# A change to a kernel

A Trainium2 kernel in raw Bass. Each change is traced through the code before it is run; then its result is given, and at the end why.

## The inputs

From the reference program:

~~~python
D_MODEL = 1024
BATCH = 1
SEQ = 512
DEPTH = 1
D_RNN = D_MODEL
RG_HEADS = 4
RG_BLOCK = D_RNN // RG_HEADS
RG_C = 8.0
CONV4_WIDTH = 4
D_CONV = D_MODEL
CONV3_WIDTH = 3
D_FF = ((8 * D_MODEL + 3 * 256 - 1) // (3 * 256)) * 256
PLE_DIM = 256
EPS = 1e-6
IN_SPLITS = (D_RNN, D_RNN, D_CONV, D_CONV, D_CONV, D_MODEL, D_MODEL)
W_IN = sum(IN_SPLITS)
IN_OFFSETS = tuple(int(v) for v in np.cumsum(IN_SPLITS)[:-1])
NEG_INF = -1e30
FORCE_SCORE = 1e9
ROPE_THETA = 500000.0
Q_BLOCK = 128
A_HEADS = 8
A_KV_HEADS = 2
A_HEAD_DIM = 64
A_ROPE_DIM = A_HEAD_DIM // 4
CMP_LEN = 32
CMP_STRIDE = 16
CMP_HIDDEN = 256
SLC_LEN = 64
SLC_TOPK = 16
WINDOW = 512
A_WIDTH = A_HEADS * A_HEAD_DIM
A_KV_WIDTH = A_KV_HEADS * A_HEAD_DIM
B_HEADS = 8
Q_LORA = 256
KV_LORA = 128
B_NOPE = 64
B_ROPE = 32
B_V = 64
B_QK = B_NOPE + B_ROPE
B_WIDTH = B_HEADS * B_V
MIX_WIDTH = A_WIDTH + B_WIDTH
IN_WIDTH = sum(IN_SIZES)
P_HEADS = 8
N_KEYS = 128
N_EXPERTS = N_KEYS * N_KEYS
P_KEY_DIM = 256
P_TOPK = 16
def setup_inputs(seed=0):
    out = dict(first_inputs(seed))
    for name, value in second_inputs(seed + 1).items():
        if name != "x":
            out[name + "_2"] = value
    return out
def setup_inputs(seed=0):
    import zlib
    import numpy as np
    out = dict(_drawn_inputs(seed))
    spreads = {}
    factors = {'b_rg_r': 8.0,
     'b_rg_i': 8.0,
     'g_ple': 6.576,
     'norm1_gain_2': 3.051,
     'nsa_q_gain_2': 8.0,
     'nsa_kc_gain_2': 8.0,
     'nsa_ks_gain_2': 8.0,
     'nsa_kw_gain_2': 8.0,
     'mla_q_lora_gain_2': 5.869,
     'mla_kv_lora_gain_2': 5.195,
     'mla_q_gain_2': 6.182,
     'mla_k_gain_2': 5.782,
     'out_gain_a_2': 5.44,
     'out_gain_b_2': 5.339,
     'norm2_gain_2': 8.0,
     'peer_w_q_2': 5.312,
     'peer_sub_keys_2': 5.328,
     'peer_u_2': 5.869,
     'peer_v_2': 5.294}
    for name, (base, spread) in spreads.items():
        noise = np.random.default_rng([zlib.crc32(name.encode()), seed]).standard_normal(out[name].shape)
        drawn = base * np.exp(spread * noise) if base else spread * noise
        out[name] = __import__('jax').numpy.asarray(drawn.astype(out[name].dtype))
    for name, factor in factors.items():
        out[name] = (out[name] * factor).astype(out[name].dtype)
    return out
~~~

## The kernel

This version passes the check below. Parts that the changes do not touch are left out, as marked.

~~~python
from contextlib import ExitStack
import numpy as np
import concourse.bass as bass
from concourse import mybir
ALU = mybir.AluOpType
ACT = mybir.ActivationFunctionType
F32 = mybir.dt.float32
BF16 = mybir.dt.bfloat16
F16 = mybir.dt.float16
F32R = mybir.dt.float32r
AX_X = mybir.AxisListType.X
P = 128
T = 512
D = 1024
DC = D // P
# ... lines 16 to 20 left out
A_H, A_G, A_D = 8, 2, 64
A_R = A_H // A_G
A_ROT = 16
CMP_LEN, CMP_STRIDE = 32, 16
N_CMP = (T - CMP_LEN) // CMP_STRIDE + 1
B_H, B_NOPE, B_ROPE, B_V = 8, 64, 32, 64
B_QK = B_NOPE + B_ROPE
Q_LORA = 256
TT = T // P
# ... lines 30 to 33 left out
E_H, E_K, N_KEYS = 8, 16, 128
# ... lines 35 to 39 left out
PICKS = E_H * E_K
# ... lines 41 to 44 left out
ROW_SLOTS = 8
# ... lines 46 to 57 left out
X_LOADS = 4
RING = 4
UNIT = FC // 2 * P
PAR = {}
def _columns():
    at = 0
# ... lines 64 to 72 left out
U_OUT = U_BLOCK + HEADS_RG * 16
U_FF = U_OUT + DC
FH = FC // 2
U_DOWN = U_FF + 2 * FH
# ... lines 77 to 79 left out
U_GATE = U_PLE + 2
U_END1 = U_GATE + DC
U_IN2 = U_END1
U_TOK = U_IN2 + 14
# ... lines 84 to 87 left out
U_OUT2 = U_CMP2 + 1
# ... lines 89 to 93 left out
def _cst():
    at = 0
    for name, n in (("ones", P), ("ident", P), ("blk", P), ("rot_a", P), ("rot_b", P), ("heads4", 4), ("causal", P),
# ... lines 97 to 99 left out
    return at
N_CST = _cst()
N_SPLIT = U_TOK + 2
# ... lines 103 to 111 stand in the diff
Z_UNIT = [0, 1, 2, 3, 4, 5, 8, 9, 10, 11, 12, 13, 14, 15]
Z_SPLIT = {"rx": 0, "ry": 1, "cb": 2, "cc": 3, "cx": 4, "gr": 5, "gc": 6}
RG_UNIT = 6
# ... lines 115 to 119 left out
OUT_AT = {o: n for n, o in enumerate(OUTPUTS)}
SQUARES = [("in", 0), ("in", 1), ("in", 2), ("in", 3)] + [("in", IN_K + k) for k in range(2)] + \
          [("in", IN_Q + r) for r in range(A_R)] + [("qn", j) for j in range(4)] + [("qr", j) for j in range(2)] + \
# ... lines 123 to 141 left out
class Order:
    def __init__(self, eng, sem):
        self.eng, self.sem, self.base, self.n, self.per = eng, sem, 0, 0, 0
    def __call__(self, ins):
        ins.then_inc(self.sem, 1)
        self.n += 1
        self.eng.wait_ge(self.sem, self.base + self.n)
    def enter(self, i, per):
        self.start, self.per = self.base + self.n, per
        self.base, self.n = i * per + self.start, 0
    def leave(self, passes):
        assert self.n == self.per, self.n
        self.base, self.n = self.start + passes * self.per, 0
def build(nc, xT_in, par_in, pT_in, cst_in, stream, pos_in, u_in, v_in, rows_in, out, dense, gelu):
    with ExitStack() as ctx:
        def sb(name, shape, dt=F32, c=ctx):
            return c.enter_context(nc.sbuf_tensor(name, shape, dt))
        def sem(name):
            return ctx.enter_context(nc.semaphore(name))
        ps = ctx.enter_context(nc.psum_tensor("ps", [P, 8, T], F32))
# ... lines 162 to 164 left out
        ones = cst[:, 0:P]
        x = sb("x", [P, DC, T])
        rstd = sb("rstd", [P, T])
        zero = sb("zero", [P, 1])
        rn = sb("rn", [P, 2, TT])
# ... lines 170 to 174 left out
        with ExitStack() as brief:
            il1 = sb("il1", [P, 2, T], F32R, c=brief)
        hnt = sb("hnt", [P, 2, T])
        spl = sb("spl", [P, 2, 2, SPLIT], F32R)
        lat = ExitStack()
        mqk = sb("mqk", [B_QK, 2 * B_H, T], c=lat)
        lat.close()
# ... lines 182 to 187 stand in the diff
        mixl = sb("mixl", [P, DC, T], F32R, c=mix)
        mix.close()
        merged = sb("merged", [P, DC, T], c=one)
        pw = merged
        mix = ExitStack()
# ... lines 193 to 212 left out
        third = ExitStack()
# ... lines 214 to 216 left out
        w3 = sb("w3", [P, 2, D], F32R, c=rg)
        rg.close()
        acth = sb("acth", [P, FH, T], F32R, c=one)
        actl = sb("actl", [P, FH, T], F32R, c=one)
        sg = sb("sg", [P, 2, T], c=one)
# ... lines 222 to 227 stand in the diff
        kcn = sb("kcn", [P, 1, A_G * N_CMP], c=two)
        vct = sb("vct", [P, A_G, A_D], c=two)
        vtok = sb("vtok", [P, TT, VW], c=two)
# ... lines 231 to 236 stand in the diff
        kcd = sb("kcd", [P, 4, T], c=pre)
        blk = sb("blk", [P, 2, CMP_LEN // 2, A_G * N_CMP], c=pre)
        with ExitStack() as brief:
            sq3 = sb("sq3", [P, 6, T], F32, c=brief)
# ... lines 241 to 245 left out
        sqc = sb("sqc", [A_D, A_G * N_CMP], c=pre)
        sb("sqc_end", [P, 32], c=pre)
        with ExitStack() as brief:
            il2 = sb("il2", [P, 2, T], F32R, c=brief)
        mqr = sb("mqr", [P, 2, T], c=pre)
        rt = sb("rt", [P, 2, 2, T], c=pre)
        ih = sb("ih", [P, DC, T], F32R, c=pre)
        pre.close()
# ... lines 254 to 263 stand in the diff
        gst = sb("gst", [P, 4, TD], c=ex)
        queries = ExitStack()
        qp = sb("qp", [P, 2 * E_H, T], c=queries)
        queries.close()
        rare = sb("rare", [P, ROW_SLOTS, D], c=ex)
        ch = ExitStack()
        raw = ExitStack()
        hu = sb("hu", [P, DC, T], F32R, c=raw)
# ... lines 272 to 319 left out
        cast_done, cast_used, kr_copied, mid_ready = sem("cast_done"), sem("cast_used"), sem("kr_copied"), sem("mid_ready")
        rope_ang, rope_ready = sem("rope_ang"), sem("rope_ready")
        at_s, at_max, at_exp, at_scale, at_t, at_ev, at_pv, at_out = (
            sem(f"at_{v}") for v in ("scores", "max", "exp", "scale", "transposed", "evacuated", "pv", "out"))
# ... lines 324 to 331 left out
        wt_high, wt_low = sem("wt_high"), sem("wt_low")
# ... lines 333 to 339 left out
        unit_done = sem("unit_done")
# ... lines 341 to 345 left out
        row_cast, row_ready, raw_high, raw_low = sem("row_cast"), sem("row_ready"), sem("raw_high"), sem("raw_low")
        gate_scaled, ff_root, gate_root, gate_mul = sem("gate_scaled"), sem("ff_root"), sem("gate_root"), sem("gate_mul")
# ... lines 348 to 359 stand in the diff
        xt_done, place_ready, dot_done = (sem(v) for v in ("xt_done", "place_ready", "dot_done"))
        acc_done, dots_gelu, rare_share = (sem(v) for v in ("acc_done", "dots_gelu", "rare_share"))
        u_row = [sem(f"u_row{k}") for k in range(ROW_SLOTS)]
        v_row = [sem(f"v_row{k}") for k in range(ROW_SLOTS)]
        def pc(name, n=1, at=0):
            return par[:, PAR[name] + at:PAR[name] + at + n]
        def cc(name, rows=P):
            a, b = CST[name]
            return cst[0:rows, a:b]
        GROUPS = [(g, b, r) for r in range(A_R) for g in range(A_G) for b in ("slc", "win", "cmp")] + \
                 [(h % 2, "mla", h) for h in range(B_H)]
# ... lines 371 to 376 stand in the diff
            g, kind, at = GROUPS[n]
            col = (R_MQ + at * TT if kind == "mla" else R_Q + (at * A_G + g) * TT) + qt
# ... lines 379 to 383 left out
        def parts_of(u):
            if u == U_IN2 + 2:
                return hh[:, 0:4, :].rearrange("p (a k) t -> p a (k t)", a=2)
            if u >= U_TOK:
                rows = (hl, hh)[u - U_TOK][:, :, :].rearrange("p c t -> p (c t)")
# ... lines 389 to 392 left out
        def _(sp_):
            sp_.dma_start(par[:, :], par_in).then_inc(loaded, 16)
            for k in range(X_LOADS):
                part = slice(k * DC // X_LOADS, (k + 1) * DC // X_LOADS)
                sp_.dma_start(x[:, part, :], xT_in[:, part, :]).then_inc(x_loaded[k], 16)
                if k == 0:
                    sp_.dma_start(cst[:, :], cst_in).then_inc(loaded, 16)
            for s in range(RING):
                sp_.dma_start(ring[:, s, 0:D], stream[s, :, 0:D]).then_inc(w_ready[s], 16)
            def unit_load(i, s, n):
                sp_.wait_ge(unit_done, i * RING + (s + 1))
                sp_.dma_start(ring[:, s, 0:n], stream[bass.ds(i * RING + (RING + s), 1), :, 0:n]
                              .rearrange("a p n -> p (a n)")).then_inc(w_ready[s], 16)
            with sp_.Fori(0, U_FF // RING) as i:
                for s in range(RING):
                    unit_load(i, s, D)
            sp_.dma_start(pT[:, :, :], pT_in).then_inc(p_loaded, 16)
            sp_.dma_start(posi[:, :], pos_in).then_inc(p_loaded, 16)
            with sp_.Fori(U_FF // RING, U_PLE // RING) as i:
                for s in range(RING):
# ... lines 413 to 419 stand in the diff
                sp_.wait_ge(lo_done, i * RING + (j + 1))
                unit = u_in[bass.ds(i * RING + j, 1), :, :]
                sp_.dma_start(ring[:, j, 0:D], unit.rearrange("a p n -> p (a n)")).then_inc(w_ready[j], 16)
            def v_load(i, j):
                sp_.wait_ge(lo_done, i * RING + (N_KEYS + j + 1))
                unit = v_in[bass.ds(i * RING + j, 1), :, :]
                sp_.dma_start(ring[:, j, 0:D], unit.rearrange("a p n -> p (a n)")).then_inc(w_ready[j], 16)
            def save(i, j):
                sp_.wait_ge(gelu_done, i * 4 + (4 + j + 1))
                sp_.dma_start(gelu[:, bass.ds(i * 4 + j, 1), :], gst[:, j:j + 1, :]).then_inc(gelu_saved[j], 16)
# ... lines 430 to 434 left out
            def store(i, k):
                sp_.wait_ge(gx_evac, i * 16 + (SPREAD_BANKS + 8 * (k + 1)))
                sp_.dma_start(dense[:, :, bass.ds(i * 2 + k, 1), :].rearrange("p q b n -> p q (b n)"),
                              stage[:, k, :, :].rearrange("p (q a) t -> p q (a t)", a=QUAD)).then_inc(g_stored[k], 16)
            def quad(i, s):
                sp_.dma_start(gl[:, s, :, :], gelu[:, bass.ds(i * 16 + s * QUAD, QUAD), :]).then_inc(quad_ready[s], 16)
                sp_.dma_start(gw[:, s, :, :], dense[:, bass.ds(i * 4 + s, 1), :, :].rearrange("p q b n -> p (q b) n"))\
                    .then_inc(quad_ready[s], 16)
            for j in range(RING):
                sp_.wait_ge(unit_done, U_EXP - RING + j + 1)
# ... lines 445 to 461 left out
            for i in range(U_PLAIN // 4 + 2 + SLABS, N_KEYS // 4):
                for j in range(RING):
                    u_load(i, j)
                    save_late(i, j)
                    if N_KEYS - 4 * i - j in (5, 3, 1):
                        if early == 0:
                            for k in range(2):
                                sp_.wait_ge(g_stored[k], 16 + 16 * ((SLABS + 1 - k) // 2))
                            for k in range(4):
                                sp_.wait_ge(gelu_saved[k], 16 + 16 * 4)
# ... lines 472 to 478 left out
            for j in range(4):
                sp_.wait_ge(gelu_saved[j], 16 + 16 * (N_KEYS // 4))
            for i in range(1, N_KEYS // 4):
# ... lines 482 to 484 left out
                if q < N_QUADS:
                    if q >= 4:
                        sp_.wait_ge(wl_ready, (q - 4) * QUAD + QUAD)
                    quad(q // 4, q % 4)
            for c in range(DC):
                sp_.wait_ge(y_add, c + 1)
                sp_.dma_start(out[:, (c + 4) % DC, :], x[:, (c + 4) % DC, :]).then_inc(out_done, 16)
            sp_.wait_ge(out_done, 16 * DC)
        @block.tensor
        def _(pe):
# ... lines 495 to 498 left out
            def split_products(bank, w, k0, kn, n, high, low, first, last, ready=None):
                for k in range(kn):
                    if ready is not None:
                        pe.wait_ge(ready[0], ready[1] + k + 1)
                    for part, rhs in ((0, high), (0, low), (1, high)):
                        m = pe.matmul(ps[:, bank, :], w[:, part, k0 + k * n:k0 + k * n + P], rhs(k),
                                      start=first and k == 0 and part == 0 and rhs is high,
                                      stop=last and k == kn - 1 and part == 1)
                return m
            def x_chunk(bank, u, i=None, per=0, ready=None, at=0, w=None, rows=(hh, hl)):
# ... lines 509 to 519 stand in the diff
                for t in range(TT):
                    m = pe.matmul(ps[:, 7, t:t + 1], rows[:, t * P:(t + 1) * P], ones[:, 0:1], start=True, stop=True)
                m.then_inc(col_used, 1)
            def row(n):
                at = COLUMNS.index(n)
                pe.wait_ge(col_inverse, at + 1)
                for t in range(TT):
# ... lines 527 to 537 stand in the diff
                        pe.wait_ge(z_evac, HEADS_RG * 14 + c + 4)
                    else:
                        pe.wait_ge(x_add, X_BASE[U_OUT] + c + 1)
                    pe.wait_ge(wt_low, U_OUT + c + 1)
                return split_products(3 + c % 4, w4[:, :, :] if c == 2 else spl[:, c % 2, :, :], k0 * P, k1 - k0, P, lambda k: mixh[(k0 + k) // 4][:, (k0 + k) % 4, :],
                                      lambda k: mixl[:, k0 + k, :], k0 == 0, k1 == DC, ready)
            def feed(c, u, i=None):
                j = c % 2
                pe.wait_ge(gate_scaled, i * 2 + (c + 1) if i is not None else c + 1)
                x_chunk(2 * j, u, i, 4, (raw_low, 0) if c == 0 else None).then_inc(unit_done, 1)
# ... lines 548 to 550 left out
                x_chunk(2 * j + 1, u + 1, i, 4).then_inc(unit_done, 1)
            def down(half, base, c, i=None):
                at = 0 if i is None else i * 4
                pe.wait_ge(x_add, at + (X_BASE[U_DOWN] + half * DC + c + 1))
                pe.wait_ge(wt_low, at + (base + c + 1))
                if c == 0:
                    split_products(3, spl[:, 0, :, :], 0, FH - 1, P, lambda k: acth[:, k, :], lambda k: actl[:, k, :],
                                   True, False)
                    pe.wait_ge(ff_act, 2 + (half + 1) * FH)
# ... lines 560 to 564 left out
                m.then_inc(unit_done, 1)
# ... lines 566 to 568 left out
            def recurrence(i):
                for g in range(2):
                    w = need(RG_UNIT + g, i, 16)
                    for o in range(2):
# ... lines 573 to 578 left out
                        m.then_inc(unit_done if o else rg_ready, 1)
            def head(i, k0):
                for k in range(k0, len(Z_ORDER)):
# ... lines 582 to 587 left out
                    x_chunk(k % Z_BANKS, Z_UNIT[k], i, 16, w=w).then_inc(unit_done, 1)
            pe.wait_ge(z_evac, 2)
            for k in range(DC):
                pe.wait_ge(hl_ready, k + 1)
                for u in range(2):
                    if k == 0:
                        pe.wait_ge(wt_low, u + 1)
# ... lines 595 to 825 left out
            pe.matmul(ps[0:A_G * N_CMP, 3, S_KC:S_KC + 1], sqc[:, :], cst[0:A_D, 0:1], start=True, stop=True).then_inc(sum_done, 1)
# ... lines 827 to 832 left out
            pe.matmul(ps[:, 6 + n % 2, 0:A_G * N_CMP], rr[0:A_G * N_CMP, R_KC:R_KC + 1].to_broadcast([A_G * N_CMP, P]),
                      cst[0:A_G * N_CMP, CST["ident"][0]:CST["ident"][0] + A_G * N_CMP], start=True, stop=True).then_inc(cast_done, 1)
            def scores(n, qt):
# ... lines 836 to 838 left out
                if n:
                    pe.wait_ge(at_exp, (n - 1) * TT + qt + 1)
# ... lines 841 to 850 left out
                m.then_inc(at_s, 1)
# ... lines 852 to 860 left out
            def output(n, kt):
# ... lines 862 to 864 left out
                if kt == 0:
                    pe.wait_ge(at_ev, (n + 1) * TT)
                    if head >= 2:
                        pe.wait_ge(at_out, head - 1)
# ... lines 869 to 880 left out
                if kind == "cmp" or kt == TT - 1:
                    m.then_inc(at_pv, 1)
# ... lines 883 to 899 stand in the diff
                    col = t * E_H + h
                    m = pe.matmul(ps[:, 6, col:col + 1], qs[:, 2 * h % 4, t * P:(t + 1) * P], ones[:, 0:1],
                                  start=True, stop=True)
                m.then_inc(qs_used, 1)
            for c in range(2 * E_H):
                if c >= 4:
                    pe.wait_ge(qp_evac, 2 * (c - 3))
                x_chunk(c % 4, c, ready=(raw_low, 2 * DC) if c == 0 else None, at=N_SPLIT + DC, rows=(hu, lu)).then_inc(unit_done, 1)
                if c == 0:
                    added_column(7)
                elif c == 1:
# ... lines 911 to 928 left out
            pe.sem_inc(unit_done, 2)
# ... lines 930 to 999 left out
            for j in range(4):
                v_unit(0, j, first=j == 0)
# ... lines 1002 to 1006 left out
        @block.scalar
        def _(eng):
# ... lines 1009 to 1023 stand in the diff
                    eng.wait_ge(col_add, at + c - SQ_RING)
                dst = (sq7 if n == 7 else sq1)[:, (c - 1) % SQ_RING, :] if c else ps[:, 7, :]
                eng.activation(dst, x[:, c, :], ACT.Square).then_inc(col_sq, 1)
            def column_root(n):
                at = COLUMNS.index(n)
                eng.wait_ge(col_used, at + 1)
                eng.activation(rn[:, 0, :], ps[:, 7, 0:TT], ACT.Sqrt, scale=1.0 / D, bias=pc("eps")).then_inc(col_root, 1)
            def row_copy(n):
                eng.wait_ge(row_cast, COLUMNS.index(n) + 1)
                eng.activation(rstd[:, :], ps[:, 7, :], ACT.Copy).then_inc(row_ready, 1)
            def raw_parts(n, added, g, high):
                for c in range(DC):
                    eng.wait_ge(x_add, added + c + 1)
                    eng.activation(high[:, c, :], x[:, c, :], ACT.Copy, scale=pc(g, at=c)).then_inc(raw_high, 1)
# ... lines 1038 to 1044 left out
            eng.activation(sp[:, 1, :], sp[:, 0, :], ACT.Exp, scale=-1.0).then_inc(sp_exp, 1)
# ... lines 1046 to 1053 left out
            def z(i, k, func, dst, **kw):
                eng.wait_ge(unit_done, i * 16 + (Z_UNIT[k] + 1))
                eng.activation(dst, ps[:, k % Z_BANKS, :], func, **kw).then_inc(z_evac, 1)
            def mix_parts(n, ready):
                eng.wait_ge(chunk_done, ready)
                eng.activation(mixh[n // 4][:, n % 4, :], merged[:, n, :], ACT.Copy).then_inc(mix_high, 1)
            def head(i, first=False):
                for k, (name, a) in enumerate(Z_ORDER):
                    if k == 6:
                        for g, (dst, b) in enumerate(((r_g, "b_r"), (i_g, "b_i"))):
                            for o in range(2):
                                if o:
                                    eng.wait_ge(unit_done, i * 16 + (RG_UNIT + g + 1))
# ... lines 1067 to 1147 left out
            for o, (kind, j) in enumerate(OUTPUTS):
# ... lines 1149 to 1154 left out
                elif kind == "in":
# ... lines 1156 to 1166 left out
                    if j == IN_KR:
                        eng.wait_ge(with_eps, 1)
                        eng.activation(rr[:, R_CQ:R_CKV + TT], rr[:, R_CQ:R_CKV + TT], ACT.Sqrt).then_inc(root_done, 1)
                    elif j == IN_Q:
                        eng.wait_ge(with_eps, 2)
                        keys = rr[:, R_K:R_K + 2 * A_G * TT]
                        eng.activation(keys, keys, ACT.Sqrt).then_inc(root_done, 1)
# ... lines 1174 to 1179 left out
                elif kind in ("qn", "kn"):
                    for a in range(2):
                        rows = slice(a * B_NOPE, (a + 1) * B_NOPE)
                        eng.activation(mqk[0:B_NOPE, (kind == "kn") * B_H + 2 * j + a, :], b[rows, :], ACT.Copy,
                                       scale=gain("mla_gain", 2 * (kind == "kn"), rows))
# ... lines 1185 to 1188 left out
                elif kind == "vm":
                    eng.activation(vm[:, j, :], b, ACT.Copy).then_inc(in_evac, 1)
                    if j == 2:
                        eng.wait_ge(mla_sums, 1)
                        eng.activation(rr[:, R_Q:R_Q + 2 * A_R * TT], rr[:, R_Q:R_Q + 2 * A_R * TT], ACT.Sqrt)
                        root(rr[:, R_MQ:R_MQ + 2 * B_H * TT], rr[:, R_MQ:R_MQ + 2 * B_H * TT], B_QK).then_inc(root_done, 1)
                elif kind == "cmp":
                    eng.activation(hid[:, j // 2, j % 2, :], b[:, 0:A_G * N_CMP], ACT.Gelu_apprx_tanh).then_inc(in_evac, 1)
                elif kind == "kc":
                    eng.activation(kcn[:, 0, :], b[:, 0:A_G * N_CMP], ACT.Copy, scale=gain("kc_gain"))
                    eng.activation(sqc[:, :], b[0:A_D, 0:A_G * N_CMP], ACT.Square).then_inc(in_evac, 1)
# ... lines 1200 to 1204 left out
            eng.activation(rr[0:A_G * N_CMP, R_KC:R_KC + 1], ps[0:A_G * N_CMP, 3, S_KC:S_KC + 1], ACT.Sqrt, scale=1.0 / A_D,
                           bias=par[0:A_G * N_CMP, PAR["eps"]:PAR["eps"] + 1]).then_inc(root_done, 1)
            def probs(n, qt):
                nk = keys_of(n, qt)
                eng.wait_ge(at_max, n * TT + qt + 1)
                if n >= 2:
                    eng.wait_ge(at_t, (n - 2) * TT + qt + 1)
                eng.activation(pr[:, n % 2, qt, 0:nk], ps[:, qt, 0:nk], ACT.Exp, bias=st[:, n % 2, qt, 3:4], scale=root_of(n, qt),
                               accum_out=st[:, n % 2, qt, 1:2]).then_inc(at_exp, 1)
            def turned(n, qt):
                eng.wait_ge(at_t, n * TT + qt + 1)
                if n >= 2:
                    eng.wait_ge(at_pv, n - 1)
# ... lines 1218 to 1224 stand in the diff
                    if 1 <= n <= GN:
                        turned(n - 1, qt)
                if n - 2 in HEAD_LAST:
                    head = HEAD_LAST.index(n - 2)
                    rows = slice(head % 2 * A_D, (head % 2 + 1) * A_D)
# ... lines 1230 to 1244 stand in the diff
                if c == 2:
                    row_copy(7)
                elif 3 <= c < 3 + DC // 2:
                    high_of(7, 2 * (c - 3))
                    high_of(7, 2 * (c - 3) + 1)
                eng.wait_ge(unit_done, U_WQ + c + 1)
                eng.activation(qp[:, c, :], ps[:, c % 4, :], ACT.Copy).then_inc(qp_evac, 1)
                if c >= 4:
                    eng.wait_ge(qs_used, c // 2 - 1)
                eng.activation(qs[:, c % 4, :], ps[:, c % 4, :], ACT.Square).then_inc(qp_evac, 1)
            def high(e, j):
                eng.wait_ge(w_ready[j % RING], e * (16 // RING) + (16 * (U_EXP // RING + 1) - j % RING * (16 // RING)))
                eng.wait_ge(e_done, e + 1)
                eng.activation(spl[:, j % 2, 0, 0:D], ring[:, j % RING, 0:D], ACT.Copy).then_inc(hi_done, 1)
            eng.sem_inc(e_done, 2)
            eng.wait_ge(unit_done, U_KEYS)
# ... lines 1261 to 1267 left out
            for t in TILE_ORDER:
                for b in range(4):
                    eng.wait_ge(sk_done, n + 1)
                    for j in range(2):
                        h = 2 * b + j
                        eng.activation(s_sb[:, t, 2 * h:2 * h + 2, :].rearrange("p a n -> p (a n)"),
                                       ps[:, n % 4, j * 256:(j + 1) * 256], ACT.Copy,
                                       scale=ssq[:, 0, t * E_H + h:t * E_H + h + 1]).then_inc(sk_evac, 1)
# ... lines 1276 to 1290 left out
            def w_high(i, k):
                eng.wait_ge(mul_done, i * 8 + (k // 2 + 1))
                eng.activation(wsp[:, k % 2, 0, 0:TD], gl[:, k // QUAD, k % QUAD, :], ACT.Copy).then_inc(wh_ready, 1)
# ... lines 1294 to 1335 left out
        def _(dve):
# ... lines 1337 to 1362 left out
            def add_square(n, c):
                rows = sq7 if n == 7 else sq1
# ... lines 1365 to 1403 left out
                step(dve.tensor_tensor(prod[:, a, 2:], zb["cc"][:, a, :], zb["cx"][:, a, :], ALU.mult))
                step(dve.tensor_scalar(zb["cc"][:, a, :], prod[:, a, 0:T], pd("conv3_w", c), None, ALU.mult))
# ... lines 1406 to 1463 left out
            def residual(u, c):
                dve.wait_ge(unit_done, u + c + 1)
                dve.tensor_tensor(x[:, c, :], x[:, c, :], ps[:, 3 + c % 4, :], ALU.add).then_inc(x_add, 1)
# ... lines 1467 to 1522 left out
            def in_squares(c):
# ... lines 1524 to 1526 left out
                for k in range(2):
                    total = ps[:, 7 - k, :]
# ... lines 1529 to 1560 left out
            step(dve.tensor_copy(identb[:, :], cc("ident")))
# ... lines 1562 to 1629 left out
            for s in range(2):
                dve.wait_ge(in_evac, OUT_AT["qr", s] + 1)
                a, b = halves_of(f"qr{s}", mqr[:, s, :], 2)
                for j in range(4):
                    part = slice(j * B_ROPE, (j + 1) * B_ROPE)
# ... lines 1635 to 1666 left out
            dve.wait_ge(cast_done, 4 + B_H)
            for g in range(A_G):
                lo, part = slice(g * A_D, (g + 1) * A_D), slice(g * N_CMP, (g + 1) * N_CMP)
                o = dve.tensor_tensor(kcz[lo, g, :], kcn[lo, 0, part], ps[lo, 6 + (3 + B_H) % 2, part], ALU.mult)
            o.then_inc(mid_ready, 1)
            def tops(n, qt):
                dve.wait_ge(at_s, n * TT + qt + 1)
# ... lines 1674 to 1677 left out
                dve.tensor_tensor(s_[:, 3:4], s_[:, 0:1], root_of(n, qt), ALU.mult).then_inc(at_max, 1)
            def shares(n, qt):
                g, kind, at = GROUPS[n]
                p_, s_ = pr[:, n % 2, qt, 0:keys_of(n, qt)], st[:, n % 2, qt, :]
                dve.wait_ge(at_exp, n * TT + qt + 1)
                if kind == "cmp" and qt == 0:
                    step(dve.tensor_scalar(s_[:, 1:2], s_[:, 1:2], 1e-20, None, ALU.max))
                step(dve.reciprocal(s_[:, 2:3], s_[:, 1:2]))
                if kind == "mla":
                    o = dve.tensor_scalar(p_, p_, s_[:, 2:3], None, ALU.mult)
                else:
                    col = 2 * P + (g * A_R + at) * 3 + ("cmp", "slc", "win").index(kind)
# ... lines 1690 to 1712 stand in the diff
            column_inverse(7)
            root, squared = rn[:, 0, :], rn[:, 1, :]
            dve.wait_ge(col_inverse, len(COLUMNS))
# ... lines 1716 to 1722 left out
            every_head = lambda z: z.unsqueeze(2).to_broadcast([P, TT, E_H])
# ... lines 1724 to 1728 left out
            def top16(lists, between=None):
                for half in range(2):
                    part = slice(8 * half, 8 * half + 8)
# ... lines 1732 to 1743 left out
            def dot(s, i=None):
                row = s % ROW_SLOTS
                count = 16 * (s // ROW_SLOTS + 1)
                dve.wait_ge(u_row[row], count if i is None else i * 16 + count)
# ... lines 1748 to 1846 left out
            first, left = last + 1, PICKS - s
# ... lines 1848 to 1859 left out
            def low(i, k):
# ... lines 1861 to 1886 left out
            for c in range(DC):
                dve.wait_ge(y_part, c + 1)
                xs = x[:, (c + 4) % DC, :]
                dve.tensor_tensor(xs, xs, ps[:, (c + 4) % DC, :], ALU.add).then_inc(y_add, 1)
        @block.gpsimd
        def _(pool):
            pool.iota(iota[:, :, :], pattern=[[1, N_KEYS], [0, 2]], base=0, channel_multiplier=0,
                      allow_small_or_imprecise_dtypes=True).then_inc(iota_ready, 1)
            def unit_parts(j, count, n=D, w=None):
                w = spl[:, j % 2, :, :] if w is None else w
                pool.tensor_copy(w[:, 0, 0:n], ring[:, j, 0:n]).then_inc(wt_high, 1)
                pool.wait_ge(wt_high, count)
                pool.tensor_tensor(w[:, 1, 0:n], ring[:, j, 0:n], w[:, 0, 0:n].bitcast(F32), ALU.subtract).then_inc(wt_low, 1)
            pool.memset(zero[:, :], 0.0).then_inc(zero_ready, 1)
            pool.wait_ge(zero_ready, 1)
            for j in range(RING):
                pool.wait_ge(w_ready[j], 16)
                if j == 3:
                    pool.wait_ge(unit_done, 2)
# ... lines 1906 to 1908 left out
            def single(u, n=D, free=None):
                pool.wait_ge(w_ready[u % RING], 16 * (u // RING + 1))
                pool.wait_ge(unit_done, u - 1 if free is None else free)
                unit_parts(u % RING, u + 1, n, parts_of(u))
            def whole(count):
                pool.wait_ge(wt_low, count)
                pool.sem_inc(wt_high, 1)
                pool.sem_inc(wt_low, 1)
# ... lines 1917 to 1932 left out
            for u in range(U_GATE, U_TOK):
                if u == U_IN2 + 2:
                    single(u, free=U_IN2)
                elif u in (U_GATE, U_GATE + 1, U_IN2 + 4):
# ... lines 1937 to 1941 left out
            pool.wait_ge(unit_done, N_SPLIT)
            pool.wait_ge(turn_ready, 1)
# ... lines 1944 to 1953 stand in the diff
                pool.tensor_tensor(spl[:, j % 2, 1, 0:D], ring[:, j, 0:D], spl[:, j % 2, 0, 0:D].bitcast(F32),
                                   ALU.subtract).then_inc(lo_done, 1)
# ... lines 1956 to 1987 left out
X_BASE = {U_OUT: 0, U_DOWN: 4 + DC, U_GATE: 8 + 3 * DC, U_OUT2: 8 + 4 * DC}
# ... lines 1989 to 2007 left out
def _constants():
    c = np.zeros((P, N_CST), np.float32)
    put = lambda name, v: c.__setitem__((slice(None), slice(*CST[name])), v)
    row = np.arange(P)
# ... lines 2012 to 2056 left out
    at = np.cumsum((0, 512, 128, 128, 128, 128, 128, 128, 24, Q_LORA, 128, B_ROPE))
# ... lines 2058 to 2119 left out
~~~

## The check

Each version is built for the chip and then run in the instruction-level simulator with its race detector on. The run must end, and the outputs must be finite and agree with the reference within bounds. A version can fail by a data race, a semaphore race, a deadlock, NaN or inf, wrong values, a read of memory that it has not written, or a refusal by the build. The simulator fills memory that was never written with NaN and refuses most reads of bytes that still belong to an earlier tile.

## Change 1, to the kernel above

~~~diff
--- before.py
+++ after.py
@@ -103,9 +103,7 @@
 SPLIT = UNIT
 PARTED = [0, 7]
 COLUMNS = [0, 1, 2, 7]
-ROWS = {5: 4, 6: 4}
-SQ_AT = {5: 0, 6: 4}
-HN_AT = {0: 0, 5: DC, 6: DC + 4, 7: 2 * DC}
+HN_AT = {0: 0, 7: DC}
 SQ_RING = 4
 Z_ORDER = [("rx", 0), ("rx", 1), ("ry", 0), ("cb", 0), ("cc", 0), ("cx", 0),
            ("gr", 0), ("gc", 0), ("ry", 1), ("cb", 1), ("cc", 1), ("cx", 1), ("gr", 1), ("gc", 1)]
@@ -182,6 +180,8 @@
         hh = sb("hh", [P, DC, T], F32R)
         hl = sb("hl", [P, DC, T], F32R)
         both = ExitStack()
+        with ExitStack() as brief:
+            w5 = sb("w5", [P, 2, D], F32R, c=brief)
         rope = sb("rope", [P, 4, T], c=both)
         one = ExitStack()
         mix = ExitStack()
@@ -222,6 +222,8 @@
         sq1 = sb("sq1", [P, DC, T], c=one)
         one.close()
         two = ExitStack()
+        with ExitStack() as brief:
+            oah = sb("oah", [P, 4, T], F32R, c=brief)
         qk = sb("qk", [P, A_R + 2, T], c=two)
         rr = sb("rr", [P, R_CQ2 + TT], c=two)
         cols = sb("cols", [P, 6, TT], c=two)
@@ -231,6 +233,8 @@
         with ExitStack() as brief:
             il0 = sb("il0", [P, 4, T], F32R, c=brief)
         vm = sb("vm", [P, TT, B_H * B_V], c=two)
+        with ExitStack() as brief:
+            oal = sb("oal", [P, 4, T], F32R, c=brief)
         kz = sb("kz", [P, 2 * A_G, T], c=two)
         kcz = sb("kcz", [P, A_G, N_CMP], c=two)
         pre = ExitStack()
@@ -254,10 +258,12 @@
         il = [part[:, k, :] for part, n in ((il0, 4), (il1, 2), (il2, 2)) for k in range(n)]
         mean_in, mean_both, eps_both, both_sq = (cols[:, k, :] for k in range(4))
         pr = sb("pr", [P, 2, TT, T], c=two)
-        sq2 = pr[:, :, :, :].rearrange("p a b t -> p (a b) t")
         pt = sb("pt", [P, 2, TT, T], c=two)
         st = sb("st", [P, 2, TT, 4], c=two)
         oall = sb("oall", [P, DC, T], c=two)
+        w7 = sb("w7", [P, 2, D], F32R, c=two)
+        sqo = sb("sqo", [P, 3, T], c=two)
+        out_w = [spl[:, 0, :, :], spl[:, 1, :, :], w5[:, :, :], w7[:, :, :]]
         two.close()
         both.close()
         ex = ExitStack()
@@ -348,12 +354,14 @@
         in_high, in_low, in_sq, in_add = sem("in_high"), sem("in_low"), sem("in_sq"), sem("in_add")
         in_cols, in_means, in_roots, in_inverse = sem("in_cols"), sem("in_means"), sem("in_roots"), sem("in_inverse")
         in_rows, x_scaled, with_eps = sem("in_rows"), sem("x_scaled"), sem("with_eps")
-        sq_ready, ss_ready, rms_ready, hn_ready = sem("sq_ready"), sem("ss_ready"), sem("rms_ready"), sem("hn_ready")
+        hn_ready = sem("hn_ready")
+        o_sum, o_col, o_root, o_inverse, o_row, o_ready, pool_order = (
+            sem(v) for v in ("o_sum", "o_col", "o_root", "o_inverse", "o_row", "o_ready", "pool_order"))
         z_evac, xc_ready, rg_ready, rg_evac = sem("z_evac"), sem("xc_ready"), sem("rg_ready"), sem("rg_evac")
         th_ready, m2_ready, mlt_ready, a_ready = sem("th_ready"), sem("m2_ready"), sem("mlt_ready"), sem("a_ready")
         chunk_done, sp_exp, sp_ready, sp_abs = sem("chunk_done"), sem("sp_exp"), sem("sp_ready"), sem("sp_abs")
         silu_done, ff_act, ff_mul, ff_high = sem("silu_done"), sem("ff_act"), sem("ff_mul"), sem("ff_high")
-        mix_high, mix_low, out_high, out_low = sem("mix_high"), sem("mix_low"), sem("out_high"), sem("out_low")
+        mix_high, mix_low = sem("mix_high"), sem("mix_low")
         x_add = sem("x_add")
         ple_evac, gate_done = sem("ple_evac"), sem("gate_done")
         out_done = sem("out_done")
@@ -371,6 +379,7 @@
         GN = len(GROUPS)
         HEAD_LAST = [n for n, (g, kind, at) in enumerate(GROUPS) if kind in ("cmp", "mla")]
         HEAD_OF = [sum(last < n for last in HEAD_LAST) for n in range(GN)]
+        COLUMN_A, ROW_A = 27, 29
         def keys_of(n, qt):
             return N_CMP if GROUPS[n][1] == "cmp" else (qt + 1) * P
         def root_of(n, qt):
@@ -413,7 +422,10 @@
                     unit_load(i, s, UNIT)
             for u in range(U_PLE + RING, N_UNITS):
                 n = 4 * VW if U_TOK <= u < N_SPLIT else D
-                sp_.wait_ge(unit_done, u - RING + 1)
+                if U_OUT2 <= u - RING < U_OUT2 + 4:
+                    sp_.wait_ge(wt_low, N_SPLIT + u - RING - U_OUT2 + 1)
+                else:
+                    sp_.wait_ge(unit_done, u - RING + 1)
                 sp_.dma_start(ring[:, u % RING, 0:n], stream[u, :, 0:n]).then_inc(w_ready[u % RING], 16)
             sp_.sem_inc(lo_done, RING)
             def u_load(i, j):
@@ -509,11 +521,6 @@
                 pe.wait_ge(wt_low, at + u + 1 if i is None else i * per + (u + 1))
                 return split_products(bank, spl[:, u % 2, :, :] if w is None else w, 0, DC, P, lambda k: rows[0][:, k, :],
                                       lambda k: rows[1][:, k, :], True, True, ready)
-            def norm(n):
-                for c in range(ROWS[n]):
-                    pe.wait_ge(sq_ready, SQ_AT[n] + c + 1)
-                    m = pe.matmul(ps[:, 7, :], ones, sq2[:, c, :], start=c == 0, stop=c == ROWS[n] - 1)
-                m.then_inc(ss_ready, 1)
             def added_column(n):
                 pe.wait_ge(col_add, (COLUMNS.index(n) + 1) * (DC - 1))
                 rows = (sq7 if n == 7 else sq1)[:, SQ_RING, :]
@@ -527,11 +534,6 @@
                     m = pe.matmul(ps[:, 7, t * P:(t + 1) * P], rn[:, 0, t:t + 1].to_broadcast([P, P]), cc("ident"),
                                   start=True, stop=True)
                 m.then_inc(row_cast, 1)
-            def residual(u, c, at, ready=None):
-                pe.wait_ge(x_add, X_BASE[u] + c + 1)
-                pe.wait_ge(wt_low, at + c + 1)
-                split_products(3 + c % 4, spl[:, c % 2, :, :], 0, DC, P, lambda k: hh[:, k, :], lambda k: hl[:, k, :],
-                               True, True, ready).then_inc(unit_done, 1)
             def mixed(c, k0, k1, ready=None):
                 if k0 == 0:
                     if c < 4:
@@ -883,17 +885,58 @@
             pe.wait_ge(mid_ready, 1)
             for qt in range(TT):
                 scores(0, qt)
+            def o_column(rows):
+                for t in range(TT):
+                    m = pe.matmul(ps[:, 0, P + t:P + t + 1], sqo[:, rows, t * P:(t + 1) * P], ones[:, 0:1], start=True, stop=True)
+                m.then_inc(o_col, 1)
+            def o_rows(parts, at=0):
+                for t, part in enumerate(parts, at):
+                    m = pe.matmul(part, rn[:, 0, t:t + 1].to_broadcast([P, P]), cc("ident"), start=True, stop=True)
+                m.then_inc(o_row, 1)
             for u in range(GN * TT + TT + 1):
+                if u == COLUMN_A * TT:
+                    pe.wait_ge(o_sum, 1)
+                    pe.wait_ge(at_exp, u + 1)
+                    o_column(0)
+                elif u == ROW_A * TT:
+                    pe.wait_ge(o_inverse, 1)
+                    pe.wait_ge(at_exp, u + 1)
+                    o_rows([ps[:, 0, (t + 1) * P:(t + 2) * P] for t in range(TT - 1)])
+                elif u == ROW_A * TT + 1:
+                    pe.wait_ge(at_exp, u + 1)
+                    o_rows([ps[:, 1, 2 * P:3 * P]], TT - 1)
                 if u + TT < GN * TT:
                     scores(u // TT + 1, u % TT)
                 if u > TT:
                     output((u - TT - 1) // TT, (u - TT - 1) % TT)
                 if u < GN * TT:
                     turn(u // TT, u % TT)
-            norm(5)
-            norm(6)
-            for c in range(DC):
-                residual(U_OUT2, c, N_SPLIT, (out_low, 0) if c == 0 else None)
+            def half_products(c, half):
+                high, low = ((oah, oal), (hh, hl))[half]
+                at = 4 * half
+                ready = None if c else (mix_low, DC + at)
+                return split_products(3 + c % 4, out_w[c if c < 4 else c % 2], at * P, 4, P, lambda k: high[:, at + k, :],
+                                      lambda k: low[:, at + k, :], half == 0, half == 1, ready)
+            def first_half(c):
+                pe.wait_ge(x_add, X_BASE[U_OUT2] + c + 1)
+                pe.wait_ge(wt_low, N_SPLIT + c + 1)
+                half_products(c, 0)
+            for c in range(4):
+                if c == 3:
+                    pe.wait_ge(at_out, A_H + B_H - 1)
+                first_half(c)
+                if c == 0:
+                    pe.wait_ge(o_sum, 3)
+                    o_column(1)
+                elif c == 1:
+                    pe.wait_ge(o_inverse, 2)
+                    pe.wait_ge(at_out, A_H + B_H)
+                    o_rows([ps[:, 7, t * P:(t + 1) * P] for t in range(TT)])
+            for c in range(4):
+                half_products(c, 1).then_inc(unit_done, 1)
+            for c in range(4, DC):
+                first_half(c)
+                half_products(c, 1).then_inc(unit_done, 1)
             def head_sum(h):
                 pe.wait_ge(qs_sum, h + 1)
                 for t in range(TT):
@@ -1009,15 +1052,6 @@
             def high_of(n, c):
                 eng.wait_ge(hn_ready, HN_AT[n] + c + 1)
                 eng.activation(hh[:, c, :], hnt[:, c % 2, :], ACT.Copy).then_inc(hh_ready, 1)
-            def squares(n, src, at=0):
-                for c in range(ROWS[n]):
-                    if n > 5:
-                        eng.wait_ge(ss_ready, n - 5)
-                    eng.activation(sq2[:, c, :], src[:, at + c, :], ACT.Square).then_inc(sq_ready, 1)
-            def rms(n, width=D):
-                eng.wait_ge(ss_ready, n - 4)
-                eng.wait_ge(hn_ready, HN_AT[n])
-                eng.activation(rstd[:, :], ps[:, 7, :], ACT.Sqrt, scale=1.0 / width, bias=pc("eps")).then_inc(rms_ready, 1)
             def square_of(n, c):
                 at = COLUMNS.index(n) * (DC - 1)
                 if c > SQ_RING:
@@ -1218,7 +1252,15 @@
                 tiles = 1 if GROUPS[n][1] == "cmp" else qt + 1
                 eng.activation(pt[:, n % 2, 0:tiles, qt * P:(qt + 1) * P],
                                ps[:, 4 + qt % 2, 0:tiles * P].rearrange("p (k q) -> p k q", q=P), ACT.Copy).then_inc(at_ev, 1)
+            def o_inverse_root():
+                eng.activation(rn[:, 0, :], ps[:, 0, P:P + TT], ACT.Sqrt, scale=1.0 / (A_H * A_D), bias=pc("eps")).then_inc(o_root, 1)
             for n in range(GN + 2):
+                if n == COLUMN_A + 1:
+                    eng.wait_ge(o_col, 1)
+                    eng.wait_ge(at_max, n * TT + 1)
+                    o_inverse_root()
+                elif n == GN:
+                    eng.activation(rn[:, 1, 1:2], zero[:, :], ACT.Sqrt)
                 for qt in range(TT):
                     if n < GN:
                         probs(n, qt)
@@ -1230,15 +1272,11 @@
                     eng.wait_ge(at_pv, n - 1)
                     eng.activation(oall[rows, head // 2, :], ps[rows, 6 + head % 2, :], ACT.Copy).then_inc(at_out, 1)
             eng.wait_ge(at_out, A_H + B_H)
-            squares(5, oall)
-            rms(5, A_H * A_D)
-            squares(6, oall, 4)
-            for half in range(2):
-                if half:
-                    rms(6, B_H * B_V)
-                for c in range(4 * half, 4 * half + 4):
-                    eng.wait_ge(hn_ready, HN_AT[5] + c + 1)
-                    eng.activation(hh[:, c, :], oall[:, c, :], ACT.Copy).then_inc(out_high, 1)
+            eng.wait_ge(o_col, 2)
+            o_inverse_root()
+            for c in range(4, DC):
+                eng.wait_ge(o_ready, c + 1)
+                eng.activation(hh[:, c, :], oall[:, c, :], ACT.Copy).then_inc(mix_high, 1)
             raw_parts(7, X_BASE[U_OUT2] + 4, "norm2", hu)
             column_root(7)
             for c in range(2 * E_H):
@@ -1690,23 +1728,42 @@
                     o = dve.tensor_scalar(p_, p_, s_[:, 2:3], vtok[:, qt, col:col + 1], ALU.mult, ALU.mult)
                 o.then_inc(at_scale, 1)
             dve.wait_ge(in_evac, len(OUTPUTS))
+            def o_inverted(n):
+                dve.wait_ge(o_root, n)
+                dve.reciprocal(rn[:, 0, :], rn[:, 0, :]).then_inc(o_inverse, 1)
+            def o_scaled(c, row):
+                return dve.scalar_tensor_tensor(out=oall[:, c, :], in0=oall[:, c, :], scalar=pc("out_gain", at=c), in1=row,
+                                                op0=ALU.mult, op1=ALU.mult)
             for u in range(GN * TT + 1):
+                if 0 <= u - (ROW_A + 1) * TT < 2:
+                    dve.wait_ge(at_s, u + 1)
+                    dve.wait_ge(o_row, u - (ROW_A + 1) * TT + 1)
+                    if u % TT == 0:
+                        step(dve.tensor_copy(rstd[:, 0:3 * P], ps[:, 0, P:4 * P]))
+                    else:
+                        step(dve.tensor_copy(rstd[:, 3 * P:T], ps[:, 1, 2 * P:3 * P]))
                 if u < GN * TT:
                     tops(u // TT, u % TT)
                 if u:
                     shares((u - 1) // TT, (u - 1) % TT)
+                if u == (COLUMN_A + 1) * TT + 1:
+                    o_inverted(1)
+                elif 0 < u - (ROW_A + 1) * TT < 5:
+                    o_scaled(u - (ROW_A + 1) * TT - 1, rstd[:, :]).then_inc(o_ready, 1)
             dve.sem_inc(x_add, 4)
-            for c in range(DC + 1):
+            dve.wait_ge(at_out, A_H + B_H)
+            dve.wait_ge(o_sum, 2)
+            step(dve.tensor_tensor(sqo[:, 2, :], oall[:, DC - 1, :], oall[:, DC - 1, :], ALU.mult))
+            dve.tensor_tensor(sqo[:, 1, :], sqo[:, 1, :], sqo[:, 2, :], ALU.add).then_inc(o_sum, 1)
+            o_inverted(2)
+            dve.wait_ge(o_row, 3)
+            for c in range(4, DC + 1):
                 if c < DC:
-                    if c % 4 == 0:
-                        dve.wait_ge(rms_ready, 1 + c // 4)
-                        step(dve.reciprocal(rstd[:, :], rstd[:, :]))
-                    dve.scalar_tensor_tensor(out=oall[:, c, :], in0=oall[:, c, :], scalar=pc("out_gain", at=c),
-                                             in1=rstd[:, :], op0=ALU.mult, op1=ALU.mult).then_inc(hn_ready, 1)
-                if c:
-                    dve.wait_ge(out_high, c)
+                    o_scaled(c, ps[:, 7, :]).then_inc(o_ready, 1)
+                if c > 4:
+                    dve.wait_ge(mix_high, DC + c - 4)
                     dve.tensor_tensor(hl[:, c - 1, :], oall[:, c - 1, :], hh[:, c - 1, :].bitcast(F32), ALU.subtract)\
-                        .then_inc(out_low, 1)
+                        .then_inc(mix_low, 1)
             for c in range(DC):
                 residual(U_OUT2, c)
                 raw_part(7, c, "norm2", hu, lu)
@@ -1944,10 +2001,36 @@
             pool.tensor_copy(mqk[B_NOPE:B_QK, B_H:, :], kr[B_NOPE:B_QK, :].unsqueeze(1).to_broadcast([B_ROPE, B_H, T]))\
                 .then_inc(kr_copied, 1)
             pool.wait_ge(kr_copied, 1)
+            step = Order(pool, pool_order)
+            def tile_squares(tile, total, first):
+                pool.wait_ge(at_out, 2 * tile + 2)
+                o = oall[:, tile, :]
+                step(pool.tensor_tensor(sqo[:, total if first else 2, :], o, o, ALU.mult))
+                if not first:
+                    return pool.tensor_tensor(sqo[:, total, :], sqo[:, total, :], sqo[:, 2, :], ALU.add)
             for c in range(DC + 2 * E_H):
                 u = U_OUT2 + c
                 pool.wait_ge(w_ready[u % RING], 16 * (u // RING + 1))
-                pool.wait_ge(unit_done, u - 1 if c >= 2 else N_SPLIT)
+                if c < 4:
+                    if c == 2:
+                        pool.wait_ge(mid_ready, 1)
+                    unit_parts(u % RING, N_SPLIT + c + 1, w=out_w[c])
+                    if c < 3:
+                        continue
+                    tile_squares(0, 0, True)
+                    for tile in range(1, 3):
+                        step(tile_squares(tile, 0, False))
+                    tile_squares(3, 0, False).then_inc(o_sum, 1)
+                    pool.wait_ge(o_sum, 1)
+                    tile_squares(4, 1, True)
+                    step(tile_squares(5, 1, False))
+                    for k in range(4):
+                        pool.wait_ge(o_ready, k + 1)
+                        step(pool.tensor_copy(oah[:, k, :], oall[:, k, :]))
+                        pool.tensor_tensor(oal[:, k, :], oall[:, k, :], oah[:, k, :].bitcast(F32), ALU.subtract).then_inc(mix_low, 1)
+                    tile_squares(6, 1, False).then_inc(o_sum, 1)
+                    continue
+                pool.wait_ge(unit_done, u - 3 if c < 6 else u - 1)
                 unit_parts(u % RING, N_SPLIT + c + 1)
             def column(i, j):
                 pool.wait_ge(hi_done, i * RING + (j + 1))
~~~

### Trace

1. Hunks in order.
- Tables: `ROWS` and `SQ_AT` go; `HN_AT[7]` becomes DC.
- SBUF: `w5` lies over `rope`, `oah` over the head of `qk`, `oal` over `kz`; `w7` and `sqo` follow `oall`; `sq2` goes.
- Semaphores: `sq_ready`, `ss_ready`, `rms_ready`, `out_high`, `out_low` go; `o_*` and `pool_order` come; `mix_high` and `mix_low` are reused.
- Sync: ring reloads after the first four U_OUT2 units wait on `wt_low`.
- PE: `norm` and `residual` go; `o_column` and `o_rows` use banks 0, 1, 7; U_OUT2 is split into halves in banks 3..6.
- ACT: two roots into `rn`; high parts only for c = 4..7.
- DVE: row copies into `rstd`, scaling of tiles 0..3 inside attention, the rest after it.
- Pool: `out_w` parts, squares, and `oah`/`oal` parts.

2. Counts. `hn_ready` loses the DC increments of the old output scaling, and `HN_AT[7]` drops by DC. `mix_high` starts at DC from the first mixer; ACT's c=4 makes DC+1, and DVE at c=5 waits DC+1. `mix_low` goes from DC to DC+4 by Pool, then to DC+8 by DVE. DVE's increments need `o_row` 3, which PE issues after `first_half(0)` waited for DC+4. No DVE increment can stand in for a Pool one.

3. Ring and weight slots. The reload of the slot of unit U_OUT2+k waits `wt_low >= N_SPLIT+k+1`, after both Pool reads. Pool c=4 waits `unit_done` U_OUT2+1, c=5 waits U_OUT2+2, c=6 waits U_OUT2+5: exactly the last users of that `spl` half. `w5` is written at c=2 after `mid_ready`, which DVE raises after its printed rope work.

4. Early column. GROUPS has 24+8 = 32 entries. At u=108 PE waits `at_exp` 109, so bank 0 is free of group 27's tile 0. It writes columns 128..131; `scores(28,0)` uses 128 keys, columns 0..127. ACT waits `at_max` 113 before reading bank 0, after PE and DVE have finished there, and the next scores there wait `at_exp` 113. The `start` flags clear bits, not data, as the Trainium skill's PSUM page states. This holds.

5. Early row. At u=116 PE writes bank 0 columns 128..511 after `at_exp` 117; at u=117 it writes bank 1 columns 256..383 after 118. Groups 30's scores take 0..127 and 0..255. DVE at u=120 and 121 waits `at_s` 121 and 122 and the rows, copies, then does `tops`; ACT's exp waits `at_max`. No bank collision. Is there a cycle? `o_sum` 1 needs `at_out` 8, which ACT reaches at n=25; `o_col` 1 is needed by ACT at n=28; `o_root` 1 precedes `probs(28,0)`, and DVE waits for it at u=113. The chain runs forward.

6. Pool squares. `tile_squares` orders the write of `sqo[:,2]` with `step`, and its add is waited on before the next reuse, by `step` or `o_sum`. DVE rewrites `sqo[:,2]` only after `o_sum` 2. GpSimd touches SBUF only. Operands are legal.

7. Banks at the tail. Bank 3 is free since DVE's `sem_inc(x_add, 4)` follows its wait for `at_exp` 128. Banks 4 and 5 are free by `at_ev` in `output(31,0)`. Bank 6 waits `at_out` 15 at c=3; bank 7 waits 16. Half 0 ends without a new start in half 1, each c holding its own bank, so accumulation is sound.

8. Lifetimes of the new aliases at the start. `oah` lies in `qk`, `oal` in `kz`. Their writes wait `o_ready`, first raised at u=121, in group 30. The query/key data there served groups 0..23, whose outputs were evacuated by `at_out` 8. That side closes.

9. Lifetimes at the end. PE now reads `oah`/`oal` as late as c=7: `for c in range(4, DC): first_half(c)`. Previously the output product read `hh` and `hl`, outside `both`. What does `ex` place on those bytes? Take S as the common start of `both` and `ex`.
- `rope` 8192; `qk` 6*512*4 = 12288, to S+20480; `rr` at least some bytes; `cols` 96; `kcn` 248; `vct` 512; `vtok` 4*VW*4, where columns reach 2*128+24 = 280, so at least 4480; `vm` 8192. `oal` thus starts at S+34008 or above and ends at S+42200 or above.
- `ex`: `gst` 4*TD*4, then `rare` 8*1024*4 = 32768 (`qp` is closed), then `hu` directly. TD's value is left out, but the `0:TD` rows are the token dimension; with T=512, `gst` is 8192 and `hu` starts at S+40960. A smaller TD moves it lower, onto more of `oal`.
So `hu[:,0,:]`, 2048 bytes from S+40960, lies over at least 1240 bytes of `oal`, the tail of `oal[:,3,:]`.

10. Is the first write of `hu` ordered after PE's last read of `oal`? ACT after its c=7 high part runs `raw_parts(7, X_BASE[U_OUT2] + 4, "norm2", hu)`: `eng.wait_ge(x_add, added + c + 1)`, which for c=0 is X_BASE+5, the residual of unit 0. That residual needs only `unit_done` U_OUT2+1, raised by `half_products(0, 1)`. PE still has units 1..3's second halves, then `first_half(4)`, which waits `x_add >= X_BASE+5`, the very same value. It then reads `oal[:, 3, :]`, and does so again for c=5, 6, 7. Nothing makes ACT wait for those matmuls; ACT's write of `hu[:,0]` and PE's reads are unordered.

11. Other overlaps. `w5` lies over `gst` and `oah` over `qp`. `qp` is written after `unit_done` of the query units, later on PE's queue, so that closes. `oall` starts near S+75000, above `hu` (to S+57344). Only `oal` against `hu` fails, since `pr` held these bytes before together with an idle `kz`.

12. Weighing. The row and column tricks in banks 0 and 1 close. The met fault is the missing order between ACT's `hu[:,0]` write and PE's `oal[:,3]` reads for c=4..7. The wait value is shared, so it arises on every schedule, and a race detector would report it before wrong sums reach an output. The remaining doubt is the left-out TD and the allocator's exact placement. The forecast is a data race.

Verdict before the run: it fails with a data race (chance of passing: 20 in 100).

### Result

The version failed with a data race.

~~~text
RaceCondition: Single-core race (core 0)
READ(oal) without proper synchronization with prior op WRITE(hu) which is Activation instruction #609, but this READ is only synchronized with Activation instructions through #608.
Prior Instruction I-8550 : ACT Activation wait:S[x_add]>=45 out=[dt.float32r@hu_set:[[4096, 128], [1, 512]]] in=[dt.float32@x_set:[[4096, 128], [1, 512]], 0, dt.float32@par_set+164:[[172, 128], [1, 1]], 0] func=ActivationFunctionType.Copy  update:S[raw_high]++1
Current Instruction I-5307 :  PE Matmult out=[dt.float32@ps_set+1536:[[4096, 128], [1, 512]]] in=[dt.float32r@oal_set+1024:[[2048, 128], [1, 512]], dt.float32r@spl_set+256:[[5632, 128], [1, 128]]] start_tensor_calc=False stop_tensor_calc=False tile_size=(128, 128) tile_position=(0, 0) 
~~~

## Trying a fix

Steps 9 and 10 found it. `S[x_add]>=45` is ACT's wait before writing `hu[:,0,:]`; the matmul reading `oal_set+1024` is k=2 of `first_half(4)`, bank 3. So the overlap already includes `oal[:,2,:]`. `hu` must wait for unit 7, and DVE must finish its residuals first.

~~~diff
--- before.py
+++ after.py
@@ -1278,4 +1278,5 @@
                 eng.wait_ge(o_ready, c + 1)
                 eng.activation(hh[:, c, :], oall[:, c, :], ACT.Copy).then_inc(mix_high, 1)
+            eng.wait_ge(unit_done, U_OUT2 + DC)
             raw_parts(7, X_BASE[U_OUT2] + 4, "norm2", hu)
             column_root(7)
@@ -1767,4 +1768,5 @@
             for c in range(DC):
                 residual(U_OUT2, c)
+            for c in range(DC):
                 raw_part(7, c, "norm2", hu, lu)
             column_inverse(7)
~~~

`unit_done` reaches U_OUT2+DC only after the last `oal` and `w7` reads. DVE now gives every `x_add` before `raw_part`, which likely waits for `raw_high`, so PE can finish units 4 to 7 without a cycle. Counts and space stay the same. The risk is a hidden dependence in `raw_part` on its old place between residuals, or a later overlap that this race hid; both look less likely than a pass. Chance of passing: 79 in 100.

The patched version passed the check.

The run confirms that the race is gone and no other met fault followed; the patched version was not run on a chip. The patch cures it, giving up overlap: ACT's norm2 copies and DVE's raw parts no longer run beside PE's units 4 to 7. "DVE must finish its residuals first" asks too much: `first_half(7)` waits `x_add` 48, so residuals 0 to 3 suffice. That `raw_part` waits `raw_high` is a guess at left-out lines. Moving `oal` off the bytes of `hu` is another place to mend.

## Why change 1 failed

The deciding rule comes from code and message: bytes may be written for a new buffer only where that write is ordered after the last read of the old one. The previous kernel's output product read `hh` and `hl`, allocated outside `both`, so no late reader stood on the bytes of `hu`. The Trainium skill says engines run in parallel and unsynchronised access to the same memory is a real hazard, so a chip could be harmed too, by overwritten low parts (inferred, not run).

The trace in hindsight. Step 10 decided it, and it holds.

Step 9 is off in "the tail of `oal[:,3,:]`" as the place under `hu[:,0,:]`: the reported read is k=2, so `oal[:,2,:]` is overlapped too, which does not clear `oal[:,3,:]`. The sum 34008 was a floor without `rr`. Step 12 repeats it as "PE's `oal[:,3]` reads".

Step 9 also rested on left-out `TD`, taken as at most 512, and on unseen `VW` and `rr` widths. The result settles that `oal` and `hu` overlap. The patched version supports the closing of the bank 0, 1 and 7 tricks and the ring reloads, in the simulator.

To carry over. When a new buffer is placed over dead bytes and its readers run later than before, check every later allocation on those bytes and whether each write there is ordered after the new last reader, not merely after an earlier result of the same loop.
